# A change to a kernel

A Trainium2 kernel in raw Bass. Each change is traced through the code before it is run; then its result is given, and at the end why.

## The inputs

From the reference program:

~~~python
D_MODEL = 1024
BATCH = 1
SEQ = 256
DEPTH = 2
CHUNK = 64
N_MIXERS = 4
N_A = len(range(0, DEPTH, N_MIXERS))
N_B = len(range(1, DEPTH, N_MIXERS))
N_C = len(range(2, DEPTH, N_MIXERS))
N_D = len(range(3, DEPTH, N_MIXERS))
EPS = 1e-6
Q_BLOCK = 128
MLA_HEADS = 16
MLA_NOPE = 64
MLA_ROPE = 32
MLA_QK = MLA_NOPE + MLA_ROPE
MLA_V = 64
MLA_Q_RANK = 384
MLA_KV_RANK = 256
ROPE_BASE = 10000.0
ML_HEADS = 4
ML_QK = D_MODEL // 8
ML_V = D_MODEL // 4
GATE_CAP = 15.0
GLA_HEADS = 4
GLA_K = D_MODEL // 8
GLA_V = D_MODEL // 4
GLA_GATE_RANK = 16
GLA_TAU = 16.0
CONV_WIDTH = 31
D_FF = 4 * D_MODEL
N_A_LAYERS = DEPTH // 2
N_B_LAYERS = DEPTH - N_A_LAYERS
D_FF_2 = 2816
CONV_WIDTH_2 = 3
N_HEADS = 16
N_KV_GROUPS = 4
HEADS_PER_GROUP = N_HEADS // N_KV_GROUPS
HEAD_DIM = D_MODEL // N_HEADS
N_BRANCH = 3
CMP_BLOCK = 32
CMP_STRIDE = 16
CMP_HIDDEN = 2 * HEAD_DIM
SLC_BLOCK = 64
N_SELECT = 16
WINDOW = 512
N_BUCKETS = 32
MAX_EXACT = N_BUCKETS // 2
MAX_DISTANCE = 4096
NEG = -1e30
def setup_inputs(seed=0):
    out = dict(first_inputs(seed))
    for name, value in second_inputs(seed + 1).items():
        if name != "x":
            out[name + "_2"] = value
    return out
def setup_inputs(seed=0):
    import zlib
    import numpy as np
    out = dict(_drawn_inputs(seed))
    spreads = {}
    factors = {'norm_mix': 2.83,
     'mla_q_norm': 8.0,
     'mla_kv_norm': 8.0,
     'mla_q_gain': 8.0,
     'mla_k_gain': 8.0,
     'mlstm_head_norm': 6.938,
     'ffn1_norm_2': 8.0,
     'mix_norm_2': 3.63,
     'ffn2_norm_2': 21.486,
     'attn_q_norm_2': 27.336,
     'kv_norm_2': 26.603,
     'k_norm_2': 23.448,
     'cmp_pe_k_2': 106.845,
     'cmp_pe_v_2': 199.555,
     'rel_bias_2': 29.062}
    for name, (base, spread) in spreads.items():
        noise = np.random.default_rng([zlib.crc32(name.encode()), seed]).standard_normal(out[name].shape)
        drawn = base * np.exp(spread * noise) if base else spread * noise
        out[name] = __import__('jax').numpy.asarray(drawn.astype(out[name].dtype))
    for name, factor in factors.items():
        out[name] = (out[name] * factor).astype(out[name].dtype)
    return out
~~~

## The kernel

This version passes the check below. Parts that the changes do not touch are left out, as marked.

~~~python
from contextlib import ExitStack
import numpy as np
import concourse.bass as bass
from concourse import mybir
F32 = mybir.dt.float32
F32R = mybir.dt.float32r
ACT = mybir.ActivationFunctionType
ALU = mybir.AluOpType
AX_X = mybir.AxisListType.X
P = 128
S = 256
TB = S // P
D = 1024
KD = D // P
BLK = 8
TILE = BLK * P
RING = 4
BANK = 512
# ... lines 19 to 21 left out
H, NOPE, ROPE, VD = 16, 64, 32, 64
QK = NOPE + ROPE
HALF = ROPE // 2
KQ, KKV = Q_RANK // P, KV_RANK // P
# ... lines 26 to 29 left out
FF2_TILES = -(-FF2 // BLK)
TAPS = 3
G, HG, DH = 4, 4, 64
NC, CSTRIDE, CBLOCK = 15, 16, 32
NC0 = 7
BUCKETS = 32
STAGES = [
    ("dq", 3, 3), ("dkv", 2, 2), ("kr", 1, 1), ("uk", 2, 4), ("uq", 5, 6), ("uv", 2, 4), ("wo_a", 8, 8),
# ... lines 38 to 42 left out
    ("nq", 8, 4), ("ngate", 1, 1), ("wo_n", 8, 8), ("glu_3", 44, 44), ("out_3", 24, 8),
]
TILE0, OUT0 = {}, {}
N_TILES = N_OUTS = 0
# ... lines 47 to 52 stand in the diff
                  ("kvn", 8), ("pre_1", 8), ("mid_1", 8), ("post_1", 8), ("q_norm", KQ), ("kv_norm", KKV),
                  ("head_norm", 8), ("taps", TAPS * KD), ("kc_norm", 1), ("nq_norm", 1), ("b_i", 1), ("b_f", 1),
                  ("pe_k", 16), ("pe_v", 16)]:
    VEC[_name] = N_VEC
    N_VEC += _n
ROW = {"q_gain": 0, "k_gain": QK, "nq": 2 * QK, "ks": 2 * QK + DH, "kw": 2 * QK + 2 * DH}
N_ROW = 2 * QK + 3 * DH
COPIES = 16
# ... lines 61 to 67 stand in the diff
    c = np.zeros((P, N_CONST), np.float32)
    def put(name, a):
        c[:a.shape[0], CONST[name]:CONST[name] + a.shape[1]] = a
    put("ident", np.eye(P))
    put("blockdiag", np.kron(np.eye(2), np.ones((DH, DH))))
    put("causal", np.triu(np.ones((P, P))))
    put("select", np.kron(np.eye(MH), np.ones((1, P))))
    rel = S - 1 - np.arange(2 * S)
    n = np.maximum(rel, 0)
    exact, most = BUCKETS // 2, 4096
    nf = np.maximum(n, 1).astype(np.float32)
    large = exact + (np.log(nf / np.float32(exact)) / np.float32(np.log(most / exact))
                     * np.float32(BUCKETS - exact)).astype(np.int32)
    bucket = np.where(n < exact, n, np.minimum(large, BUCKETS - 1))
    hot = np.zeros((BUCKETS + 1, 2 * S))
    hot[bucket, np.arange(2 * S)] = rel >= 0
    hot[BUCKETS] = np.where(rel < 0, NEG, 0.0)
    put("onehot", hot)
    freq = np.float32(10000.0) ** (-np.arange(HALF, dtype=np.float32) / np.float32(HALF))
    ang = (np.arange(S, dtype=np.float32)[:, None] * freq[None, :]).astype(np.float32)
# ... lines 88 to 93 stand in the diff
        c[QK + tb, at + tb * P:at + tb * P + 64] = 1.0
        c[QK + tb, at + S + tb * P + 64:at + S + (tb + 1) * P] = NEG
    return c
def build(nc, x_in, tiles, vecs, rows, consts, rel_bias, w1c_k, w1c_v, w2c_k, w2c_v, y_out):
    ctx = ExitStack()
    with ctx:
# ... lines 100 to 103 left out
        raw = [sb(f"raw{s}", [P, TILE]) for s in range(RING)]
        w_hi = [sb(f"w_hi{s}", [P, TILE], F32R) for s in range(RING)]
        w_lo = [sb(f"w_lo{s}", [P, TILE], F32R) for s in range(RING)]
        x = sb("x", [P, KD * S])
        scratch = sb("scratch", [P, 12 * S])
        half, fsum, sq = ([scratch[:, (4 * j + s) * S:(4 * j + s + 1) * S] for s in range(4)] for j in range(3))
        sil = [sb(f"sil{s}", [P, S]) for s in range(2)]
        vec = sb("vec", [P, N_VEC])
        row = sb("row", [P, N_ROW])
# ... lines 113 to 124 left out
        vtok = sb("vtok", [P, TB * 2 * G * (DH + 1) + P - DH - 1])
        kcT = sb("kcT", [P, G * NC])
        vc = sb("vc", [P, G * DH])
# ... lines 128 to 133 left out
        xs = sb("xs", [P, KD * 2 * S], F32R)
# ... lines 135 to 140 left out
        psum = ctx.enter_context(nc.psum_tensor("psum", [P, 8 * BANK], F32))
        def bank(b, a=0, z=BANK, p=slice(None)):
            return psum[p, b * BANK + a:b * BANK + z]
        def const(name, a, z, p=slice(None)):
            at = CONST[name]
            return con[p, at + a:at + z]
        ident = const("ident", 0, P)
        STAT, RB = 4, 5
        tile_loaded = [sem(f"tile_loaded{s}") for s in range(RING)]
        hi_ready, lo_ready = sem("hi_ready"), sem("lo_ready")
        tile_done = sem("tile_done")
        out_read = sem("out_read")
# ... lines 153 to 175 left out
        m_gates, m_tanh, m_rows, m_at, m_cols, m_floor, m_bcd, m_st, m_logw, m_exp, m_ptd = (
            sem(f"m_{n}") for n in ("gates", "tanh", "rows", "at", "cols", "floor", "bcd", "st", "logw", "exp", "ptd"))
        m_one_, m_num, m_hd, m_sqd, m_stdd, m_gated = (sem(f"m_{n}") for n in ("one", "num", "hd", "sqd", "stdd", "gated"))
# ... lines 179 to 188 left out
        for name, _, outs in STAGES:
# ... lines 190 to 217 left out
        HEAD_SQ = [(k_tok[:, tb * 1024:(tb + 1) * 1024], NOPE, 2 * H + tb * H) for tb in range(TB)] + [(kr_tok, ROPE, 4 * H)]
# ... lines 219 to 228 left out
        cos, sin = (con[:, CONST[n]:CONST[n] + TB * ROPE].rearrange("p (t d) -> p t d", t=TB) for n in ("cos", "sin"))
# ... lines 230 to 236 left out
        ASQ = part(2048, KD * S)
# ... lines 238 to 273 left out
        c_blk = [t[:, 0:STEPS * (G + 1) * CSTRIDE].rearrange("p (n g c) -> p n g c", n=STEPS, g=G + 1) for t in c_dup]
# ... lines 275 to 282 left out
        c_hid, c_kcsq, c_kcstd, c_kcr = ([part(c_at + 3840 + 64 * j, G * NC) for j in range(2)],
                                         *(part(c_at + 3840 + 64 * j, G * NC) for j in (2, 3, 4)))
# ... lines 285 to 318 left out
        vtok3 = vtok[:, 0:TB * 2 * G * (DH + 1)].rearrange("p (n c) -> p n c", c=DH + 1)
        PAIRS = H // 2
        n_bank = [(OUT0["nq"] + j) % 4 for j in range(4)]
        SIDE = 384
        o_bank = [(OUT0["wo_n"] + 2) % 4, (OUT0["wo_n"] + 3) % 4, 4, 5, 6, 7, 4, 5]
        oa_bank = turn_bank + score_bank + [4, 5, 6, 7]
        def out_bank(name, k):
# ... lines 326 to 333 left out
        def _(sp):
            sp.dma_start(vec[:, :], vecs).then_inc(vec_loaded, 16)
            sp.dma_start(x[:, 0:2 * S], x_in[:, 0:2 * S]).then_inc(x_loaded[0], 16)
            sp.dma_start(raw[0][:, :], tiles[0]).then_inc(tile_loaded[0], 16)
            for j in range(1, 4):
                sp.dma_start(x[:, 2 * j * S:2 * (j + 1) * S], x_in[:, 2 * j * S:2 * (j + 1) * S]).then_inc(x_loaded[j], 16)
            for s in range(1, RING):
                sp.dma_start(raw[s][:, :], tiles[s]).then_inc(tile_loaded[s], 16)
            sp.dma_start(con[:, :], consts).then_inc(loaded, 16)
            sp.dma_start(row[:, :], rows.partition_broadcast(P)).then_inc(loaded, 16)
            sp.dma_start(relb[0:BUCKETS, :], rel_bias).then_inc(loaded, 16)
            with sp.Fori(1, N_TILES // RING) as i:
                for s in range(RING):
                    sp.wait_ge(lo_ready, i * RING + (s + 1 - RING))
                    sp.dma_start(raw[s][:, :], tiles[bass.ds(i * RING + s, 1)].rearrange("o p n -> p (o n)")).then_inc(tile_loaded[s], 16)
            for t in range(N_TILES // RING * RING, N_TILES):
                s = t % RING
                sp.wait_ge(lo_ready, t + 1 - RING)
                sp.dma_start(raw[s][:, :], tiles[t]).then_inc(tile_loaded[s], 16)
# ... lines 353 to 358 left out
        def _(pool):
            pool.memset(ones[:, :], 1.0).then_inc(const_ready, 1)
            pool.memset(eps[:, :], EPS).then_inc(const_ready, 1)
            pool.wait_ge(const_ready, 2)
            pool.memset(relb[BUCKETS:BUCKETS + 1, :], 1.0).then_inc(const_ready, 1)
# ... lines 364 to 370 stand in the diff
                def then(ins):
                    then.n += 1
                    ins.then_inc(pool_step, 1)
                    pool.wait_ge(pool_step, then.n)
                then.n = first
# ... lines 376 to 379 left out
                pool.tensor_tensor(ks[:, :, :, NOPE:QK], kr3.to_broadcast([P, TB, 2, ROPE]), rk.to_broadcast([P, TB, 2, ROPE]), ALU.mult)
# ... lines 381 to 383 left out
            for j in range(2):
                pool.tensor_copy(qkT[j][QK:QK + TB, :], const("onehot", 0, 2 * S, slice(QK, QK + TB))).then_inc(a_rows, 1)
                pool.wait_ge(a_rows, j + 1)
            pool.wait_ge(lo_ready, POOL_TILES[0][0])
# ... lines 388 to 398 left out
            pool.wait_ge(lo_ready, POOL_TILES[1][0])
            for t in range(*POOL_TILES[1]):
                take_lo(t % RING, t)
            pool.wait_ge(lo_ready, POOL_TILES[2][0])
# ... lines 403 to 423 left out
        def _(act):
            def split(t, q=0):
                if isinstance(q, int) and t + RING * q >= N_TILES:
# ... lines 427 to 431 left out
                act.activation(w_hi[s][:, :], raw[s][:, :], ACT.Copy).then_inc(hi_ready, 1)
# ... lines 433 to 440 left out
            def split_x(dst, src, gain):
                act.activation(dst, src, ACT.Copy, scale=gain).then_inc(xhi_ready, 1)
            def used(name, tiles_, first=0):
                for t in range(TILE0[name] + first, TILE0[name] + tiles_):
                    split(t + RING)
            def residual_one(name):
                t0, o0, gain = TILE0[name], OUT0[name], VEC[NEXT[name]]
                act.preload_act_table(ACT.Sqrt)
                with act.Fori(0, KD // 4) as i:
                    for u in range(4):
                        xo = at(x, i * (4 * S) + u * S, S)
                        act.wait_ge(out_read, i * 4 + (o0 + u + 1))
                        split_x(at(xs, i * (8 * S) + u * 2 * S, S), xo, at(vec, i * 4 + (gain + u), 1))
# ... lines 454 to 478 left out
            def up(name):
                t0, o0 = TILE0[name], OUT0[name]
                with act.Fori(0, FF1 // 4) as i:
                    for u in range(4):
# ... lines 483 to 488 left out
                        act.activation(at(hs, i * (8 * S) + u * 2 * S, S), fsum[b][:, :], ACT.Copy).then_inc(hhi_ready, 1)
            def glu(name, between=None):
                t0, o0 = TILE0[name], OUT0[name]
                between = between or {}
                def four(i):
                    for u in range(4):
                        split(t0 + u + RING, i)
                        act.wait_ge(out_read, i * 4 + (o0 + u + 1))
                        if u % 2 == 0:
                            act.activation(sil[u // 2][:, :], fsum[(o0 + u) % 4][:, :], ACT.Silu).then_inc(sil_ready, 1)
# ... lines 499 to 519 left out
            def mla():
# ... lines 521 to 536 left out
                def squares(n):
                    src = HEAD_SQ[n][0]
                    if n >= 3:
                        act.wait_ge(head_sum, n - 2)
                    act.activation(mscr[n % 3][:, 0:src.shape[-1]], src, ACT.Square).then_inc(head_sq, 1)
# ... lines 542 to 558 left out
                def turned(i, u):
                    act.wait_ge(a_turn, i * 4 + (u + 1))
                    act.activation(qkT[u % 2][0:QK, :], bank(turn_bank[u % 2], 0, 512, slice(0, QK)), ACT.Copy).then_inc(a_qkT, 1)
# ... lines 562 to 652 left out
            def other_rows(o):
# ... lines 654 to 656 left out
                act.activation(blk[DH:P, :, g], by_step(bank(6 + o % 2, 0, S, slice(DH, P)), 1), ACT.Copy).then_inc(c_swapped, 1)
# ... lines 658 to 673 left out
            def compressed_hidden():
                act.wait_ge(c_bias, 1)
                for j in range(2):
                    act.activation(c_hid[j], bank(4, j * P, j * P + G * NC), ACT.Gelu_apprx_tanh, bias=c_pe[:, j:j + 1]).then_inc(c_gelu, 1)
            def compressed_squares():
                act.wait_ge(c_kc, 1)
                act.activation(c_kcsq, bank(6, 0, G * NC), ACT.Square).then_inc(c_kcsqd, 1)
            def compressed_roots():
                act.wait_ge(c_kcss, 1)
                act.activation(c_kcstd, bank(5, 64, 64 + G * NC), ACT.Sqrt, bias=eps[:, 0:1], scale=1.0 / DH).then_inc(c_kcstdd, 1)
# ... lines 684 to 765 left out
            for k in range(KD):
                act.wait_ge(x_loaded[k // 2], 16)
                split_x(hi_part(xs, k), x[:, k * S:(k + 1) * S], vec[:, VEC["mix_0"] + k:VEC["mix_0"] + k + 1])
# ... lines 769 to 811 left out
        def _(dve):
# ... lines 813 to 815 left out
            def hi_of(ap):
                return ap.bitcast(F32)
            def take_lo(t, q=0):
                if isinstance(q, int) and t + RING * q >= N_TILES:
                    return
                s = t % RING
# ... lines 822 to 828 stand in the diff
                dve.wait_ge(std_ready, STD0[name])
                if name in TO_ROWS:
                    then(dve.reciprocal(rb[:, :], stdb[:, :]))
# ... lines 832 to 840 left out
            def rest_x(dst, src, gain, hi, count):
                dve.wait_ge(xhi_ready, count)
                dve.scalar_tensor_tensor(out=dst, in0=src, scalar=gain, in1=hi_of(hi), op0=ALU.mult, op1=ALU.subtract).then_inc(xs_ready, 1)
# ... lines 844 to 847 left out
            def plain(name, outs, dst, p=slice(None), lo=False, between=None):
                for o in range(outs):
                    dve.wait_ge(tile_done, TILE0[name] + o + 1)
                    b = 7 if (name, o) == ("dkv", 1) else (OUT0[name] + o) % 4
                    dve.tensor_tensor(dst(o), bank(b, 0, S, p), rb[p, :], ALU.mult).then_inc(out_read, 1)
                    if lo and (name, o) != ("dq", 0):
# ... lines 854 to 863 stand in the diff
                    for t in range(tiles_(o - 1) if o else 0, tiles_(o) - 1):
                        take_lo(TILE0[name] + t + RING)
                        each(t)
                    dve.wait_ge(tile_done, TILE0[name] + tiles_(o))
                    src = bank((OUT0[name] + o) % 4)
                    if len(d.shape) == 3:
                        src = src.rearrange("p (n d) -> p n d", d=DH)
                    dve.tensor_scalar(d, src, rstd[:, col + o % 2:col + o % 2 + 1], None, ALU.mult).then_inc(out_read, 1)
# ... lines 872 to 874 left out
            def residual_one(name):
                t0, o0, norm_ = TILE0[name], OUT0[name], NEXT[name]
                if name != "cout":
                    dve.wait_ge(lo_ready, t0 + RING)
                for o in range(KD):
# ... lines 880 to 884 left out
                    rest_x(lo_part(xs, o), xo, vec[:, VEC[norm_] + o:VEC[norm_] + o + 1], hi_part(xs, o), XS0[norm_] + o + 1)
# ... lines 886 to 889 left out
            def residual(name, per):
                t0, o0 = TILE0[name], OUT0[name]
                x0 = KD * SCALED.index(name)
                def four(i):
                    for u in range(4):
                        b = (o0 + u) % 4
                        f = fsum[b][:, :]
# ... lines 897 to 906 left out
                        if name in NEXT:
                            chunk = i * (8 * S) + u * 2 * S
                            norm_ = NEXT[name]
                            rest_x(at(xs, chunk + S, S), xo, at(vec, i * 4 + (VEC[norm_] + u), 1), at(xs, chunk, S),
# ... lines 911 to 922 left out
            def h_lo(name, src, chunk, count):
                dve.wait_ge(hhi_ready, count)
                dve.tensor_tensor(at(hs, chunk + S, S), src, hi_of(at(hs, chunk, S)), ALU.subtract).then_inc(hs_ready, 1)
            def up(name):
                t0, o0, h0 = TILE0[name], OUT0[name], hid0[name]
                with dve.Fori(0, FF1 // 4) as i:
                    for u in range(4):
                        b = (o0 + u) % 4
                        f = fsum[b][:, :]
# ... lines 932 to 935 left out
            def glu(name, between=None):
                t0, o0, h0 = TILE0[name], OUT0[name], hid0[name]
                between = between or {}
                def four(i):
                    for u in range(4):
                        b = (o0 + u) % 4
                        f = fsum[b][:, :]
# ... lines 943 to 952 left out
                        if isinstance(i, int) and i * 4 + u in between:
# ... lines 954 to 992 left out
            def out_lo(name, chunks=range(KD), gain=None):
                for k in chunks:
                    dve.wait_ge(xhi_ready, XS0[name] + k + 1)
                    dve.scalar_tensor_tensor(out=lo_part(os_, k), in0=bank(out_bank(name, k), 0, S),
                                             scalar=1.0 if gain is None else vec[:, gain + k:gain + k + 1],
                                             in1=hi_of(hi_part(os_, k)), op0=ALU.mult, op1=ALU.subtract).then_inc(xs_ready, 1)
            def mla():
                plain("dq", 3, lambda o: cqf[:, o * S:(o + 1) * S], lo=True)
                plain("dkv", 2, lambda o: cqf[:, (KQ + o) * S:(KQ + o + 1) * S])
# ... lines 1002 to 1008 stand in the diff
                first, second = (ASQ[:, 0:2 * KQ * S].rearrange("p (k s) -> p k s", s=KQ * S)[:, :, n * S:(n + 1) * S] for n in range(2))
                then(dve.tensor_tensor(first, first, second, ALU.add))
                dve.tensor_tensor(ASQ[:, 0:S], ASQ[:, 0:S], ASQ[:, 2 * S:3 * S], ALU.add).then_inc(cq_added, 1)
# ... lines 1012 to 1015 left out
                def head_sums(n):
                    src, d, first = HEAD_SQ[n]
                    w = src.shape[-1]
                    dve.wait_ge(head_sq, n + 1)
                    dve.tensor_reduce(ss[:, first:first + w // d], mscr[n % 3][:, 0:w].rearrange("p (n d) -> p n d", d=d), AX_X, ALU.add)\
                       .then_inc(head_sum, 1)
                def up_kv(name, dst, g):
                    for tb in range(TB):
# ... lines 1024 to 1027 left out
                        src = bank((OUT0[name] + 2 * g + tb) % 4)
                        if name == "uv":
                            d, src = v3[:, tb * H + 8 * g:tb * H + 8 * g + 8, 0:VD], src.rearrange("p (n c) -> p n c", c=VD)
                        else:
                            d = dst[:, tb * n + g * 512:tb * n + (g + 1) * 512]
                        dve.tensor_scalar(d, src, rstd[:, col:col + 1], None, ALU.mult).then_inc(out_read, 1)
                dve.wait_ge(a_rope, 1)
                for tb in range(TB):
                    ins = dve.tensor_scalar(kr_tok[:, tb * ROPE:(tb + 1) * ROPE], bank(7, tb * ROPE, (tb + 1) * ROPE), rstd[:, tb:tb + 1],
# ... lines 1037 to 1043 left out
                dve.tensor_scalar(bias_row[:, :], bank(6, 0, 2 * S, slice(0, H)), -1.0, None, ALU.mult).then_inc(bias_done, 1)
# ... lines 1045 to 1052 left out
                then(dve.tensor_tensor(kr3, kr3, gk[:, NOPE:].unsqueeze(1).unsqueeze(1).to_broadcast([P, TB, 1, ROPE]), ALU.mult))
# ... lines 1054 to 1068 left out
                def maxima(i, u):
# ... lines 1070 to 1075 left out
                    r = r[:, :, h:h + 1] if isinstance(i, int) else r[:, :, bass.ds(h, 1)]
# ... lines 1077 to 1079 left out
                def outputs(i, u):
# ... lines 1081 to 1083 left out
                    first = i * (4 * VD) + u * VD
                    o = o3[:, :, first:first + VD] if isinstance(i, int) else o3[:, :, bass.ds(first, VD)]
# ... lines 1086 to 1089 left out
                def begin(i, u):
                    if u == 0 and not isinstance(i, int):
                        steps.base, begin.n, steps.n = i * per + (steps.n - per), steps.n, 0
                def end(i, u):
                    if u == 3 and not isinstance(i, int):
# ... lines 1095 to 1101 left out
            def mlstm():
# ... lines 1103 to 1105 left out
                for o, (dst, b) in enumerate(((m_ti, "b_i"), (m_tf, "b_f"))):
                    k = OUT0["mgate"] + o
                    dve.wait_ge(tile_done, TILE0["mgate"] + o + 1)
                    dve.tensor_tensor(dst, bank(k % 4, 0, S, slice(0, MH)), rb[0:MH, :], ALU.mult).then_inc(out_read, 1)
# ... lines 1110 to 1118 left out
                def stabilizers():
                    then(dve.tensor_tensor_scan(m_g, m_a, m_a, 0.0, ALU.max, ALU.max))
                    dve.tensor_scalar(m_ng, m_g, -1.0, None, ALU.mult)
                    dve.tensor_tensor(m_nm, m_nb, m_g, ALU.subtract).then_inc(m_rows, 1)
# ... lines 1123 to 1187 left out
            def nsa_kv():
# ... lines 1189 to 1206 left out
                for o in range(4):
# ... lines 1208 to 1212 left out
                    for e, own in enumerate((g, g + 1)):
                        rows = slice(e * DH, (e + 1) * DH)
# ... lines 1215 to 1237 left out
            def compressed():
# ... lines 1239 to 1244 left out
                for e in range(2):
                    rows = slice(e * DH, (e + 1) * DH)
# ... lines 1247 to 1252 left out
                dve.tensor_tensor(vc[0:n, :].rearrange("p (g d) -> p g d", g=G),
                                  bank(7, 0, DH, slice(0, n)).unsqueeze(1).to_broadcast([n, G, DH]),
                                  const("groups", 0, G, slice(0, n)).unsqueeze(2).to_broadcast([n, G, DH]), ALU.mult).then_inc(c_end, 1)
            def nsa():
# ... lines 1257 to 1281 left out
                def compressed_logits(g):
                    views = [(cl3[tb][:, 8 * g:8 * g + 8, 0:c], c, first) for tb, (c, first) in enumerate(((NC0, 9), (NC, 1)))]
                    for tb, (cl, c, first) in enumerate(views):
                        raw_ = bank(n_bank[tb], SIDE, BANK).rearrange("p (j x) -> p j x", j=4)[:, :, 0:2 * NC]
                        ins = dve.tensor_tensor(cl.rearrange("p (j e) c -> p j e c", e=2),
                                                raw_.rearrange("p j (e c) -> p j e c", e=2)[:, :, :, 0:c],
                                                b4[:, 8 * g:8 * g + 8, first:first + c, CSTRIDE - 1].rearrange("p (j e) c -> p j e c", e=2),
                                                ALU.add)
                    then(ins)
                    for tb, (cl, c, _) in enumerate(views):
                        ins = dve.tensor_reduce(cmx3[:, tb, 8 * g:8 * g + 8], cl, AX_X, ALU.min)
                    then(ins)
                    for tb, (cl, c, _) in enumerate(views):
                        ins = dve.tensor_tensor(cl, cl, cmx3[:, tb, 8 * g:8 * g + 8].unsqueeze(2).to_broadcast([P, 8, c]), ALU.subtract)
                    ins.then_inc(n_clog, 1)
                def compressed_turned(g):
                    src = psum[0:G * NC, 0:4 * BANK].rearrange("p (b c) -> p b c", b=4)[:, :, SIDE:]
                    dve.tensor_copy(n_cpT[0:G * NC, :].rearrange("p (b c) -> p b c", b=4), src).then_inc(n_cTs, 1)
                def compressed_scales(g):
                    dve.wait_ge(n_cexp, 2 * g + 2)
                    mine = slice(8 * g, 8 * g + 8)
# ... lines 1303 to 1307 left out
                    valid = const("valid", 0, TB).unsqueeze(2).to_broadcast([P, TB, 8])
                    then(dve.tensor_tensor(csc3[:, :, mine], csc3[:, :, mine], valid, ALU.mult))
                def compressed_outputs(g, tb):
                    if g:
                        dve.wait_ge(n_oo, 4)
                    src = psum[:, 0:4 * BANK].rearrange("p (b c) -> p b c", b=4)[:, :, SIDE:].rearrange("p b (e d) -> p b e d", e=2)
                    dve.tensor_tensor(n_oc[:, tb * 512:(tb + 1) * 512].rearrange("p (b e d) -> p b e d", b=4, e=2), src,
# ... lines 1315 to 1346 left out
                query_sums(0)
                query_scales(0)
                dve.wait_ge(bias_in, 16 * (P // COPIES))
# ... lines 1350 to 1356 stand in the diff
                query_scales(1)
                for k in range(PAIRS):
                    if k + 1 < PAIRS:
# ... lines 1360 to 1383 left out
            for k in range(KD):
                g = VEC["mix_0"] + k
                rest_x(lo_part(xs, k), x[:, k * S:(k + 1) * S], vec[:, g:g + 1], hi_part(xs, k), k + 1)
# ... lines 1387 to 1389 left out
            def squares(chunks, others, out=None):
                a, b = (ASQ[:, r[0] * S:r[1] * S] for r in (chunks, others))
# ... lines 1392 to 1433 left out
        def _(pe):
            def odd_matmul(b=7):
                pe.matmul(bank(b, 448, 508), const("blockdiag", 0, P), ones[:, 0:60], start=True, stop=True)
            def narrow_product(out_bank, lhs, k, src, first, last, inside=None):
                s, c = lhs
                x_hi, x_lo = src[:, k * 2 * S:k * 2 * S + S], src[:, k * 2 * S + S:(k + 1) * 2 * S]
                out = bank(out_bank, 0, S)
                pe.matmul(out, w_hi[s][:, c:c + P], x_hi, start=first, stop=False)
                pe.matmul(out, w_hi[s][:, c:c + P], x_lo, start=False, stop=False)
# ... lines 1443 to 1448 stand in the diff
                    for tb in range(TB):
                        for k, col in ((0, 4), (KQ, 6)):
                            ins = pe.matmul(bank(STAT, col + tb, col + tb + 1), ASQ[:, k * S + tb * P:k * S + (tb + 1) * P], ones[:, 0:1],
# ... lines 1452 to 1462 left out
            def feature(name, outs, xs_name, src=xs, norm_=None, between=None, norm_at=0, odd=False):
                between = between or {}
                t0, o0 = TILE0[name], OUT0[name]
                def one(u, i=0, wait_x=False):
                    side = (name, u) == ("dkv", 1)
                    s, b = (t0 + u) % RING, 7 if side else (o0 + u) % 4
                    pe.wait_ge(lo_ready, i * 4 + (t0 + u + 1))
                    if not side and not (isinstance(i, int) and o0 + u + 4 * i < 4):
                        pe.wait_ge(out_read, i * 4 + (o0 + u - 3))
# ... lines 1472 to 1478 stand in the diff
                    pe.wait_ge(out_read, o0 + 1 - 3)
                    for k in range(KD):
                        pe.wait_ge(xs_ready, XS0[xs_name] + k + 1)
                        if norm_ and k == KD - 1:
                            sums(norm_)
                        for u in range(2):
                            ins = narrow_product((o0 + u) % 4, ((t0 + u) % RING, k * P), k, src, k == 0, k == KD - 1)
# ... lines 1486 to 1505 left out
            def residual(name, per, chunks, src, ready):
                t0, o0 = TILE0[name], OUT0[name]
                for o in range(KD):
                    pe.wait_ge(out_read, o0 + o - 3)
                    for j in range(per):
                        t = t0 + o * per + j
                        pe.wait_ge(lo_ready, t + 1)
                        for k in range(min(BLK, chunks - j * BLK)):
                            c = j * BLK + k
                            if o == 0:
                                pe.wait_ge(*ready(c))
                            ins = narrow_product((o0 + o) % 4, (t % RING, k * P), c, src, c == 0, c == chunks - 1)
                        ins.then_inc(tile_done, 1)
            def residual_one(name, src, ready, between=None, odds=True):
                between = between or {}
                t0, o0 = TILE0[name], OUT0[name]
                def chunk(o, c, inside=None):
                    if c == 0:
                        pe.wait_ge(out_read, o0 + o - 3)
                        pe.wait_ge(lo_ready, t0 + o + 1)
                    ins = narrow_product((o0 + o) % 4, ((t0 + o) % RING, c * P), c, src, c == 0, c == KD - 1, inside)
# ... lines 1527 to 1539 left out
            def token_major(name, groups, chunks, k0=0, xs_name=None, src=xs, norm_=None, between=None):
                t0, o0 = TILE0[name], OUT0[name]
                for n in range(groups * chunks):
                    g, c = divmod(n, chunks)
                    s, col = (t0 + n // 2) % RING, n % 2 * 512
                    pe.wait_ge(lo_ready, t0 + n // 2 + 1)
# ... lines 1546 to 1549 left out
                    for tb in range(TB):
                        x_hi, x_lo = (src[:, (k0 + c) * 2 * S + part_ * S + tb * P:][:, 0:P] for part_ in range(2))
                        out = bank((o0 + 2 * g + tb) % 4)
                        pe.matmul(out, x_hi, w_hi[s][:, col:col + 512], start=c == 0, stop=False)
                        pe.matmul(out, x_hi, w_lo[s][:, col:col + 512], start=False, stop=False)
                        ins = pe.matmul(out, x_lo, w_hi[s][:, col:col + 512], start=False, stop=c == chunks - 1)
                    if n % 2 == 1 or n == groups * chunks - 1:
                        ins.then_inc(tile_done, 1)
                    if norm_ and n == chunks // 2:
                        sums(norm_)
                    if between and n in between:
# ... lines 1561 to 1569 stand in the diff
                for k in chunks:
                    if name == "o_n":
                        pe.wait_ge(n_oo, k + 1)
                        if k >= 4:
# ... lines 1574 to 1576 left out
                    for tb in range(TB):
                        ins = pe.transpose(bank(out_bank(name, k), tb * P, (tb + 1) * P), src[:, tb * D + k * P:tb * D + (k + 1) * P], ident)
                    ins.then_inc(o_turn[name], 1)
            def mla():
                feature("dq", 3, "mix_0", norm_="mix_0", norm_at=2)
                feature("dkv", 2, "mix_0")
                feature("kr", 1, "mix_0")
                pe.wait_ge(loaded, 16 * 3)
                pe.matmul(bank(6, 0, 2 * S, slice(0, H)), relb[:, :], const("onehot", 0, 2 * S, slice(0, BUCKETS + 1)), start=True, stop=True)\
                  .then_inc(row_ready, 1)
                token_major("uk", 2, KKV, KQ, "cq", os_, "cq", {0: lambda: turn_narrow("kr", ROPE).then_inc(a_rope, 1)})
                token_major("uq", 3, KQ, 0, "cq", os_)
                token_major("uv", 2, KKV, KQ, None, os_)
                def turn(i, u):
                    if u % 2 == 0:
                        pe.wait_ge(a_st, i * 2 + (u // 2 + 1))
                    if not (isinstance(i, int) and 4 * i + u < 2):
                        pe.wait_ge(a_qkT, i * 4 + (u - 1))
                    for n, src in enumerate((q_st, k_st)):
                        src = src[u // 2].rearrange("p (t h d) -> p t h d", t=TB, h=2)
                        for tb in range(TB):
                            at_ = (n * TB + tb) * P
                            ins = pe.transpose(bank(turn_bank[u % 2], at_, at_ + P, slice(0, QK)), src[:, tb, u % 2, :], ident)
                    ins.then_inc(a_turn, 1)
                def scores(i, u):
                    pe.wait_ge(a_qkT, i * 4 + (u + 1))
                    if not (isinstance(i, int) and 4 * i + u < 2):
# ... lines 1604 to 1607 left out
                def turn_probs(i, u):
                    pe.wait_ge(a_exp, i * 8 + 2 * (u + 1))
                    if not (isinstance(i, int) and 4 * i + u < 2):
                        pe.wait_ge(a_pTs, i * 4 + (u - 1))
                    for n in range(3):
                        ins = pe.transpose(bank(4 + u % 2, n * P, (n + 1) * P), prob[u % 2][:, n * P:(n + 1) * P], ident)
                    ins.then_inc(a_pT, 1)
                def values(i, u):
                    pe.wait_ge(a_pTs, i * 4 + (u + 1))
                    if not (isinstance(i, int) and 4 * i + u < 2):
# ... lines 1618 to 1634 left out
                def outputs_turned(i, u):
                    done = 4 * i + u if isinstance(i, int) else 0
# ... lines 1637 to 1647 left out
            def mlstm():
                def turn_rows():
                    pe.wait_ge(m_rows, 1)
                    for n, src in enumerate((m_a, m_nm)):
                        for tb in range(TB):
                            col = (n * TB + tb) * MH
                            ins = pe.transpose(bank(7, col, col + MH), src[:, tb * P:(tb + 1) * P], con[0:MH, CONST["ident"]:CONST["ident"] + MH])
# ... lines 1655 to 1711 left out
            def compressed():
# ... lines 1713 to 1715 left out
                pe.matmul(bank(6, 0, G * NC), w2c[0], c_hid[0], start=True, stop=True).then_inc(c_kc, 1)
                pe.wait_ge(c_gelu, 2)
                pe.matmul(bank(7, 0, DH, slice(0, G * NC)), c_hid[1], w2c[1][:, 0:DH], start=True, stop=True).then_inc(c_vcd, 1)
            def compressed_sums():
                pe.wait_ge(c_kcsqd, 1)
                pe.matmul(bank(5, 64, 64 + G * NC), const("blockdiag", 0, P), c_kcsq, start=True, stop=True).then_inc(c_kcss, 1)
            def nsa():
                def turn_queries(g):
# ... lines 1724 to 1726 left out
                    for j in range(4):
                        for tb in range(TB):
                            col = j % 2 * S + tb * P
                            ins = pe.transpose(bank(4 + j // 2, col, col + P), nq_tok[:, tb * D + (4 * g + j) * P:][:, 0:P], ident)
# ... lines 1731 to 1739 left out
                def compressed_turn(g):
                    pe.wait_ge(n_cexp, 2 * g + 2)
                    for tb in range(TB):
                        for j in range(2):
                            cols = (2 * g + j) * G * NC
                            pe.transpose(bank(2 * tb + j, SIDE, BANK, slice(0, G * NC)), n_cl[tb][:, cols:cols + G * NC], ident)
# ... lines 1746 to 1750 left out
                def score(k, e, br, q0, q1, k1, at_):
                    rows = slice(e * DH, (e + 1) * DH)
                    key0 = (br * 2 + k % 2) * S
                    return pe.matmul(bank(n_bank[2 * e + br], at_, at_ + k1), n_qTa[rows, k * S + q0:k * S + q1],
                                     kT[rows, key0:key0 + k1], start=True, stop=True)
# ... lines 1756 to 1772 left out
                def turn_probs(k, e):
                    h = 2 * k + e
                    pe.wait_ge(n_exp, h + 1)
                    for br in range(2):
# ... lines 1777 to 1780 left out
                        for n in range(3):
                            col = br * 384 + n * P
                            ins = pe.transpose(bank(4 + br, n * P, (n + 1) * P), n_p[e][:, col:col + P], ident)
                        ins.then_inc(n_pT, 1)
                def values(k, e):
                    h, w = 2 * k + e, (2 * k + e) % G
# ... lines 1787 to 1791 left out
                    for tb, blocks in enumerate((((0, 0),), ((1, 0), (2, 1)))):
                        for br in range(2):
                            at_ = (2 * tb + br) * P
                            for n, (block, sb_) in enumerate(blocks):
                                first_v = ((sb_ * 2 + br) * G + w) * (DH + 1)
# ... lines 1797 to 1800 left out
                    for block in BLOCKS:
                        ins = score(0, e, *block)
                    ins.then_inc(n_s, 1)
                def gate_product():
# ... lines 1805 to 1811 stand in the diff
                pe.wait_ge(n_qTd, 2)
                first_scores(0)
                gate_product()
                pe.wait_ge(out_read, OUT0["nq"] + 4)
# ... lines 1816 to 1818 left out
                turn_narrow("ngate", 3 * H).then_inc(n_gturn, 1)
# ... lines 1820 to 1844 left out
            def turn_others(name, src, ready):
                return {c: lambda c=c: turn_outputs(name, src, ready, [c + 3]) for c in range(KD - 3)}
            def after(event, first):
                return lambda c: (event, first + c + 1)
            def warm(n, b=7):
                for _ in range(n):
# ... lines 1851 to 1856 left out
            residual("down_0", FF1 // BLK, FF1, hs, after(hs_ready, hid0["up_0"]))
# ... lines 1858 to 1862 left out
            residual("down_1", FF1 // BLK, FF1, hs, after(hs_ready, hid0["up_1"]))
# ... lines 1864 to 1876 left out
def feature_tiles(w):
    k, m = w.shape[0] // P, w.shape[1] // P
    per = -(-k // BLK)
    out = np.zeros((m, P, per * BLK, P), np.float32)
    out[:, :, :k] = w.reshape(k, P, m, P).transpose(2, 1, 0, 3)
    return out.reshape(m, P, per, TILE).transpose(0, 2, 1, 3).reshape(m * per, P, TILE)
def token_tiles(w):
    k, g = w.shape[0] // P, w.shape[1] // 512
    out = np.zeros((-(-k * g // 2) * 2, P, 512), np.float32)
    out[:k * g] = w.reshape(k, P, g, 512).transpose(2, 0, 1, 3).reshape(k * g, P, 512)
    return out.reshape(-1, 2, P, 512).transpose(0, 2, 1, 3).reshape(-1, P, TILE)
def by_rows(w):
    return np.ascontiguousarray(w.reshape(-1, P, w.shape[1]).transpose(1, 0, 2).reshape(P, -1))
def narrow_tile(w):
    out = np.zeros((P, KD, P), np.float32)
    out[:, :, :w.shape[1]] = w.reshape(KD, P, -1).transpose(1, 0, 2)
    return out.reshape(1, P, TILE)
def interleave(*ws):
    k = ws[0].shape[0]
    return np.stack([w.reshape(k, -1, P) for w in ws], axis=2).reshape(k, -1)
_OUT = ((D, S), "float32")
def kernel(**inputs):
# ... lines 1899 to 1930 left out
    tiles = np.concatenate(stream)
    assert tiles.shape[0] == N_TILES
    vecs = np.zeros((P, N_VEC), np.float32)
    def put(name, v):
        v = v.reshape(-1, min(P, v.shape[-1])).T
        vecs[:v.shape[0], VEC[name]:VEC[name] + v.shape[1]] = v
# ... lines 1937 to 1945 left out
    rows = np.concatenate([a["mla_q_gain"][0], a["mla_k_gain"][0], a["attn_q_norm_2"][0], a["k_norm_2"][1], a["k_norm_2"][2]])
# ... lines 1947 to 1958 left out
~~~

## The check

Each version is built for the chip and then run in the instruction-level simulator with its race detector on. The run must end, and the outputs must be finite and agree with the reference within bounds. A version can fail by a data race, a semaphore race, a deadlock, NaN or inf, wrong values, a read of memory that it has not written, or a refusal by the build. The simulator fills memory that was never written with NaN and refuses most reads of bytes that still belong to an earlier tile.

## Change 1, to the kernel above

~~~diff
--- before.py
+++ after.py
@@ -47,6 +47,11 @@
 for _name, _tiles, _outs in STAGES:
     TILE0[_name], OUT0[_name] = N_TILES, N_OUTS
     N_TILES, N_OUTS = N_TILES + _tiles, N_OUTS + _outs
+PACKED = {TILE0["kr"]: DH, TILE0["ngate"]: DH}
+def packed_parts(tile, t):
+    width = PACKED[t]
+    chunks = tile.rearrange("p (k c) -> p k c", k=BLK)
+    return chunks[:, :, 0:width], chunks[:, :, P - width:]
 VEC = {}
 N_VEC = 0
 for _name, _n in [("mix_0", 8), ("ffn_0", 8), ("mix_1", 8), ("ffn_1", 8), ("pre_0", 8), ("mid_0", 8), ("post_0", 8),
@@ -61,7 +66,7 @@
 CONST = {}
 N_CONST = 0
 for _name, _n in [("ident", P), ("blockdiag", P), ("causal", P), ("select", MH * P), ("onehot", 2 * S), ("cos", TB * ROPE),
-                  ("sin", TB * ROPE), ("valid", TB), ("groups", G)]:
+                  ("sin", TB * ROPE), ("valid", TB), ("groups", G), ("fold", DH)]:
     CONST[_name] = N_CONST
     N_CONST += _n
 def constants():
@@ -88,6 +93,7 @@
     for name, f in (("cos", np.concatenate([np.cos(ang)] * 2, axis=1)), ("sin", np.concatenate([-np.sin(ang), np.sin(ang)], axis=1))):
         put(name, f.reshape(TB, P, ROPE).transpose(1, 0, 2).reshape(P, TB * ROPE))
     put("valid", (np.arange(S) >= CBLOCK - 1).astype(np.float32).reshape(TB, P).T)
+    put("fold", np.tile(np.eye(DH), (2, 1)))
     put("groups", np.kron(np.eye(G), np.ones((NC, 1))))
     at = CONST["onehot"]
     for tb in range(TB):
@@ -364,7 +370,11 @@
             pool.wait_ge(const_ready, 3)
             def take_lo(s, t):
                 pool.wait_ge(hi_ready, t + 1)
-                pool.tensor_tensor(w_lo[s][:, :], raw[s][:, :], w_hi[s][:, :].bitcast(F32), ALU.subtract).then_inc(lo_ready, 1)
+                if t in PACKED:
+                    (hi, lo), (exact, _) = packed_parts(w_hi[s], t), packed_parts(raw[s], t)
+                    pool.tensor_tensor(lo, exact, hi.bitcast(F32), ALU.subtract).then_inc(lo_ready, 1)
+                else:
+                    pool.tensor_tensor(w_lo[s][:, :], raw[s][:, :], w_hi[s][:, :].bitcast(F32), ALU.subtract).then_inc(lo_ready, 1)
             def stage(h, first):
                 def cols(t, size):
                     return t.rearrange("p (t c) -> p t c", t=TB)[:, :, h * size:(h + 2) * size].rearrange("p t (h d) -> p t h d", h=2)
@@ -822,7 +832,11 @@
                 if isinstance(q, int) and t + RING * q in (first for first, _ in DVE_TILES if first):
                     dve.wait_ge(lo_ready, t + RING * q)
                 dve.wait_ge(hi_ready, q * RING + (t + 1))
-                dve.tensor_tensor(w_lo[s][:, :], raw[s][:, :], hi_of(w_hi[s][:, :]), ALU.subtract).then_inc(lo_ready, 1)
+                if isinstance(q, int) and t + RING * q in PACKED:
+                    (hi, lo), (exact, _) = (packed_parts(b, t + RING * q) for b in (w_hi[s], raw[s]))
+                    dve.tensor_tensor(lo, exact, hi_of(hi), ALU.subtract).then_inc(lo_ready, 1)
+                else:
+                    dve.tensor_tensor(w_lo[s][:, :], raw[s][:, :], hi_of(w_hi[s][:, :]), ALU.subtract).then_inc(lo_ready, 1)
             def clear_sums(name):
                 dve.memset(ssq[:, :], 0.0).then_inc(ssq_ready, 1)
             def norm(name):
@@ -854,10 +868,10 @@
                         take_lo(TILE0[name] + o + RING)
                     if between and o in between:
                         between[o]()
-            def narrow(name, width, out_bank=None):
+            def narrow(name, out_bank=None):
                 b = OUT0[name] % 4
                 dve.wait_ge(tile_done, TILE0[name] + 1)
-                dve.tensor_copy(fsum[b][0:width, :], bank(out_bank or b, 0, S, slice(0, width))).then_inc(out_read, 1)
+                dve.tensor_copy(fsum[b][:, :], bank(out_bank or b, 0, S)).then_inc(out_read, 1)
             def token_major(name, outs, dst, tiles_, col=0, each=lambda t: None):
                 for o in range(outs):
                     d = dst(o)
@@ -1002,7 +1016,7 @@
                 for k in (3, 4, 0, 1, 2):
                     if k == 0:
                         take_lo(TILE0["dkv"] + RING)
-                        narrow("kr", ROPE)
+                        narrow("kr")
                     g = VEC["q_norm"] + k if k < KQ else VEC["kv_norm"] + k - KQ
                     rest_x(lo_part(os_, k), cqf[:, k * S:(k + 1) * S], vec[:, g:g + 1], hi_part(os_, k), XS0["cq"] + k + 1)
                 dve.wait_ge(sq_ready, SQ0["cq"] + 1)
@@ -1350,7 +1364,7 @@
                 evacuate(1)
                 logits(0, 0)
                 query_sums(1)
-                narrow("ngate", 3 * H, 6)
+                narrow("ngate", 6)
                 dve.wait_ge(n_cs, TB)
                 compressed_logits(0)
                 logits(0, 1)
@@ -1443,6 +1457,12 @@
                 if inside:
                     inside()
                 return pe.matmul(out, w_lo[s][:, c:c + P], x_hi, start=False, stop=last)
+            def packed_product(out_bank, lhs, k, src):
+                s, c = lhs
+                x_hi, x_lo = src[:, k * 2 * S:k * 2 * S + S], src[:, k * 2 * S + S:(k + 1) * 2 * S]
+                out = bank(out_bank, 0, S)
+                pe.matmul(out, w_hi[s][:, c:c + P], x_hi, start=k == 0, stop=False)
+                return pe.matmul(out, w_hi[s][:, c:c + P], x_lo, start=False, stop=k == KD - 1)
             def sums(name):
                 if name == "cq":
                     pe.wait_ge(cq_added, 1)
@@ -1472,7 +1492,10 @@
                     for k in range(KD):
                         if wait_x:
                             pe.wait_ge(xs_ready, XS0[xs_name] + k + 1)
-                        ins = narrow_product(b, (s, k * P), k, src, k == 0, k == KD - 1)
+                        if t0 + u in PACKED:
+                            ins = packed_product(b, (s, k * P), k, src)
+                        else:
+                            ins = narrow_product(b, (s, k * P), k, src, k == 0, k == KD - 1)
                     ins.then_inc(tile_done, 1)
                 def two():
                     pe.wait_ge(lo_ready, t0 + 2)
@@ -1561,9 +1584,10 @@
                         between[n]()
             def turn_narrow(name, width):
                 pe.wait_ge(out_read, OUT0[name] + 1)
-                f = fsum[OUT0[name] % 4][0:width, :]
+                f = fsum[OUT0[name] % 4]
                 for tb in range(TB):
-                    ins = pe.transpose(bank(7, tb * width, (tb + 1) * width), f[:, tb * P:(tb + 1) * P], const("ident", 0, width, slice(0, width)))
+                    ins = pe.matmul(bank(7, tb * width, (tb + 1) * width), f[:, tb * P:(tb + 1) * P], const("fold", 0, width),
+                                    start=True, stop=True)
                 return ins
             def turn_outputs(name, src, ready, chunks=range(KD)):
                 pe.wait_ge(*ready)
@@ -1805,7 +1829,7 @@
                     t = TILE0["ngate"]
                     pe.wait_ge(lo_ready, t + 1)
                     for k in range(KD):
-                        ins = narrow_product(6, (t % RING, k * P), k, xs, k == 0, k == KD - 1)
+                        ins = packed_product(6, (t % RING, k * P), k, xs)
                     ins.then_inc(tile_done, 1)
                 token_major("nq", 2, KD, xs_name="mid_1", norm_="mid_1", between={13: lambda: turn_queries(0)})
                 pe.wait_ge(c_end, 2)
~~~

### Trace

1. The diff, hunk by hunk.
 - Header: adds `PACKED` (tiles of `kr` and `ngate`, width `DH` = 64) and `packed_parts`, which splits a tile into two column halves of each chunk.
 - `CONST` list: adds `("fold", DH)`, 64 columns at the end of `con`.
 - `constants()`: fills it with two stacked 64x64 identities.
 - Pool `take_lo`: for a packed tile, writes into `w_hi[s]` instead of `w_lo[s]`; `lo_ready` +1 stays.
 - DVE `take_lo`: the same, guarded by `isinstance(q, int)`.
 - `narrow`: drops `width` and copies 128 rows into `fsum[b]`; two callers change.
 - PE: adds `packed_product`; `feature.one` and `gate_product` use it.
 - `turn_narrow`: two matmuls against `fold` replace two transposes, still in bank 7.

2. Tile numbers. `dq` has 3 tiles, `dkv` 2 and `kr` 1, so `TILE0["kr"]` = 5, slot 1, and `OUT0["kr"]` = 5, bank 1. `narrow_tile` writes `out[:, :, :w.shape[1]]` and leaves zeros after it. The line that builds the stream is left out, but a 32-wide `kr` and a 48-wide `ngate` in that layout put data in columns 0:32 or 0:48 of each 128-column chunk. Hence columns 64:128 of the rounded tile hold zeros before the change writes them, and overwriting loses nothing.

3. Views. `chunks[:, :, 0:width]` is [128, 8, 64]; `chunks[:, :, P - width:]` is columns 64:128, also [128, 8, 64]. In `tensor_tensor(lo, exact, hi, subtract)` all three shapes match. Output and second input share `w_hi[s]` but touch disjoint columns, so the split ports of VectorE and the eight Pool cores cannot overwrite an unread input. All operands are SBUF, partitions come from dim 0, and steps are whole elements. The output is F32R, as `w_lo` was, so the rounding of the low part is unchanged. `DH`, `BLK` and `P` are defined above the helper.

4. Who makes tile 5's low part? `plain("dq", ..., lo=True)` skips o = 0 and calls `take_lo(TILE0[name] + o + RING)` at o = 1, that is t = 5 with q = 0. The integer test holds, `5 in PACKED` holds, and the packed branch runs. For `ngate`, the tile is `TILE0["nq"] + 8`. A Pool owner would reach it as `take_lo(t % RING, t)`, also an integer. Which engine owns it lies in left-out lines, and both branches treat it alike.

5. Question: is the new write to `w_hi` ordered with ACT and PE? ACT writes `w_hi[s]` and increments `hi_ready`; the low-part instruction waits `hi_ready` for that tile, so it follows. PE's `one` waits `lo_ready` `t0 + u + 1` = 6 before its first product on tile 5, and `gate_product` waits `lo_ready, t + 1`. PE then reads hi and lo from the same buffer. The next ACT write of slot 1 is tile 9; its guarding wait is among lines 427 to 431, which are left out, but PE was already reading `w_hi[1]` up to `tile_done`, and the new writer precedes PE through `lo_ready`. A guard by `tile_done` therefore covers the new writer too.

6. What of `w_lo[1]`, now unwritten for tile 5? `packed_product` reads only `w_hi`. Does any other printed path reach tile 5 with `narrow_product`? The two-output path uses `t0 + u`, u in 0, 1, and `kr` has one output. `dkv` at u = 1 gives 4 and `dq` at u = 2 gives 2, so neither is taken for packed. Stale `w_lo` bytes meet no reader.

7. Accumulation, at k = 0, 3, 7. At k = 0 `start` is true on the x_hi product only; at k = 3 both flags are false; at k = 7 the x_lo product has `stop` true. It returns that last matmul, which carries `tile_done`. Rows 0:64 become hi·(x_hi + x_lo) and rows 64:128 lo·(x_hi + x_lo). The old sum lacked only lo·x_lo, a smaller term, so the values become marginally closer.

8. `narrow` now copies `bank(1, 0, S)`, all 128 partitions. Were rows 32:128 written? The stationary slice is `c:c + P`, 128 columns, so each matmul writes 128 partitions: yes. `fsum[1]` is `scratch[:, 1280:1536]`; rows 32:128 are newly overwritten there. Other views into `scratch` are defined partly in left-out lines; nothing printed uses only upper partitions of that range. The callers `narrow("kr")` and `narrow("ngate", 6)` match the new signature: 6 lands in `out_bank`.

9. `turn_narrow`: the stationary operand is `f[:, tb * P:(tb + 1) * P]`, [128, 128] F32; the moving one is `const("fold", 0, width)`, [128, width] F32; the output is [128, width] in bank 7. Width 32 gives columns 0:32 and 32:64; width 48 gives 0:48 and 48:96. Row p of `fold` has a one at column p mod 64, so output column c is f[c] + f[c + 64], which is hi plus lo for c below 32 or 48. That is token-major, the layout the transpose left, and consumers keep their columns.

10. Does `start=True` in bank 7 harm another group? The Trainium skill's PSUM page says it clears written-bits across the bank in touched quadrants while leaving data. The second matmul thus clears the first's bits, yet neither result is accumulated on. The `dkv` group in bank 7 ended before `kr`'s products in PE order. The printed `odd_matmul` and `compressed` writes there are single start/stop matmuls. No open group is visible.

11. Is `fsum` settled, and `con` loaded? `pe.wait_ge(out_read, OUT0[name] + 1)` follows the copy, and `pe.wait_ge(loaded, 16 * 3)` in PE's `mla` precedes the `uk` callback holding the first fold. `fold` is part of `con`, moved by the one DMA of `consts`. Its growth is 256 bytes per partition; the total cannot be formed from the printed lines.

12. Bank 6 in `gate_product`: the read widens to four quadrants, but the matmuls already wrote four, and the copy's `out_read` is the same single increment. `turn_queries` and `turn_probs` use banks 4 and 5. No semaphore count moved anywhere in the diff.

13. Weighing: no fault was found. The riskiest new access is the low-part write into `w_hi[s]`, closed by `pe.wait_ge(lo_ready, ...)` ahead of every packed product; next is the wider `fsum` copy, whose aliases are partly unseen. The forecast is that the version passes.

Verdict before the run: it passes the check (chance of passing: 87 in 100).

### Result

The version passed the check. It also gave the right result on a Trainium2 chip.

## Why change 1 passed

A near version failed with a data race:

~~~text
PsumBankConflict: PSUM bank conflict (core 0): PE WRITE(psum) and the earlier PE WRITE(psum) both use PSUM bank 7, partitions 0-31, and nothing orders them: the earlier instruction is PE instruction #171 and engine PE is only synchronized with PE instructions through #163. PSUM collision: two Tensor Engine matmuls from different row tiles (stationary operands at SBUF partitions 0 and 64, tiling mode 64x128) write the same PSUM bank quadrant (partitions 0-127 and 0-127) without ordering. The PE array runs different row tiles of one tiling mode concurrently; on trn2 this is NRT error 1004 (PSUM_COLLISION) at 4 or more fp32 columns per matmul and silently wrong sums at 1-2 columns.
[cut]
~~~

From that version to this one:

~~~diff
--- before.py
+++ after.py
@@ -67,5 +67,5 @@
 N_CONST = 0
 for _name, _n in [("ident", P), ("blockdiag", P), ("causal", P), ("select", MH * P), ("onehot", 2 * S), ("cos", TB * ROPE),
-                  ("sin", TB * ROPE), ("valid", TB), ("groups", G)]:
+                  ("sin", TB * ROPE), ("valid", TB), ("groups", G), ("fold", DH)]:
     CONST[_name] = N_CONST
     N_CONST += _n
@@ -94,4 +94,5 @@
         put(name, f.reshape(TB, P, ROPE).transpose(1, 0, 2).reshape(P, TB * ROPE))
     put("valid", (np.arange(S) >= CBLOCK - 1).astype(np.float32).reshape(TB, P).T)
+    put("fold", np.tile(np.eye(DH), (2, 1)))
     put("groups", np.kron(np.eye(G), np.ones((NC, 1))))
     at = CONST["onehot"]
@@ -1584,10 +1585,8 @@
             def turn_narrow(name, width):
                 pe.wait_ge(out_read, OUT0[name] + 1)
-                f, part_ = fsum[OUT0[name] % 4], PACKED[TILE0[name]]
+                f = fsum[OUT0[name] % 4]
                 for tb in range(TB):
-                    for first in (0, P - part_):
-                        rows = slice(first, first + part_)
-                        ins = pe.matmul(bank(7, tb * width, (tb + 1) * width), f[rows, tb * P:(tb + 1) * P],
-                                        const("ident", first, first + width, rows), start=first == 0, stop=first > 0)
+                    ins = pe.matmul(bank(7, tb * width, (tb + 1) * width), f[:, tb * P:(tb + 1) * P], const("fold", 0, width),
+                                    start=True, stop=True)
                 return ins
             def turn_outputs(name, src, ready, chunks=range(KD)):
~~~

The change puts a packed tile's rounded part in columns 0:64 and its remainder in columns 64:128 of each chunk, so each product leaves two halves on partitions 0:64 and 64:128 that must later be added. That addition is where it could most easily break. The line that keeps it right is `pe.matmul(bank(7, tb * width, (tb + 1) * width), f[:, tb * P:(tb + 1) * P], const("fold", 0, width), start=True, stop=True)`: one matmul over all 128 rows, with `fold` stacking two 64x64 identities, adds both halves inside the array.

The near version added them in PSUM. Its inner loop took `rows = slice(first, first + part_)` with `first` 0 and then 64, two matmuls into the same columns of bank 7. The message names stationary operands at SBUF partitions 0 and 64, tiling mode 64x128, with the earlier write being instruction #171. Those rows match this loop, and the repair, which changed only this loop and added the `fold` table, passed, so the fault lay in this loop. The message and the PSUM page state the deciding rule: matmuls from different row tiles of one tiling mode may not write one bank and quadrant unordered.

The rest holds as well: the remainder goes to columns disjoint from its input, and PE waits on `lo_ready` before reading either half.

The trace in hindsight. The forecast was right. Step 9 decided it: the full 128-row stationary operand and the `fold` columns give the sum of both halves. It did not ask about row tiles, the near version's fault; step 10 checked bank 7 for written-bits only.

Steps 2, 4, 5 and 8 leaned on left-out lines (stream layout, who owns `ngate`'s low part, ACT's wait before a slot is rewritten, other `scratch` views); the pass raises no fault from any of them.

To carry over. When a change splits a contraction into partition halves, check whether the halves are added by one full-height matmul or by two matmuls from different row tiles into the same PSUM bank and quadrant, which nothing orders.
